# A change to a kernel

A Trainium2 kernel in Tile. Each change is traced through the code before it is run; then its result is given, and at the end why.

## The inputs

From the reference program:

~~~python
D_MODEL = 1024
BATCH = 1
SEQ = 1024
DEPTH = 1
CHUNK = 64
D_MIX = D_MODEL
GDN_HEADS = 4
GDN_HEAD_DIM = 128
GDN_WIDTH = GDN_HEADS * GDN_HEAD_DIM
SC_WIDTH = D_MIX - GDN_WIDTH
SC_GROUPS = 8
GDN_CONV = 4
SC_CONV = 3
D_FF = -(-8 * D_MODEL // (3 * 256)) * 256
RMS_EPS = 1e-6
L2_EPS = 1e-6
Q_OFF = 0
K_OFF = GDN_WIDTH
V_OFF = 2 * GDN_WIDTH
Z_OFF = 3 * GDN_WIDTH
A_OFF = 4 * GDN_WIDTH
BETA_OFF = A_OFF + GDN_HEADS
SCB_OFF = BETA_OFF + GDN_HEADS
SCC_OFF = SCB_OFF + SC_WIDTH
SCH_OFF = SCC_OFF + SC_WIDTH
D_IN = SCH_OFF + SC_WIDTH
kernel_name = "hybrid_gdn_shortconv_adaln_block"
_drawn_inputs = setup_inputs
def setup_inputs(seed: int = 0) -> dict:
    key = jax.random.key(seed)
    ks = jax.random.split(key, 20)
    f32 = jnp.float32
    nrm = lambda k, shape, scale: jax.random.normal(k, shape, f32) * scale
    dt = jnp.exp(jax.random.uniform(ks[8], (DEPTH, GDN_HEADS), f32, math.log(1e-3), math.log(1e-1)))
    return {
        "x": nrm(ks[0], (BATCH, SEQ, D_MODEL), 1.0),
        "c": nrm(ks[1], (BATCH, D_MODEL), 1.0),
        "w_ada": nrm(ks[2], (DEPTH, D_MODEL, 6 * D_MODEL), 0.5 * D_MODEL ** -0.5),
        "b_ada": nrm(ks[3], (DEPTH, 6 * D_MODEL), 0.02),
        "norm1_w": 1.0 + nrm(ks[4], (DEPTH, D_MODEL), 0.02),
        "w_in": nrm(ks[5], (DEPTH, D_MODEL, D_IN), D_MODEL ** -0.5),
        "conv_qkv_w": nrm(ks[6], (DEPTH, GDN_CONV, 3 * GDN_WIDTH), GDN_CONV ** -0.5),
        "A_log": jnp.log(jax.random.uniform(ks[7], (DEPTH, GDN_HEADS), f32, 1.0, 16.0)),
        "dt_bias": dt + jnp.log(-jnp.expm1(-dt)),
        "gdn_norm_w": 1.0 + nrm(ks[9], (DEPTH, GDN_HEAD_DIM), 0.02),
        "conv_short_w": nrm(ks[10], (DEPTH, SC_CONV, SC_WIDTH), SC_CONV ** -0.5),
        "w_out": nrm(ks[11], (DEPTH, D_MIX, D_MODEL), D_MIX ** -0.5),
        "norm2_w": 1.0 + nrm(ks[12], (DEPTH, D_MODEL), 0.02),
        "w_gate": nrm(ks[13], (DEPTH, D_MODEL, D_FF), D_MODEL ** -0.5),
        "w_up": nrm(ks[14], (DEPTH, D_MODEL, D_FF), D_MODEL ** -0.5),
        "w_down": nrm(ks[15], (DEPTH, D_FF, D_MODEL), D_FF ** -0.5),
        "norm_f_w": 1.0 + nrm(ks[16], (D_MODEL,), 0.02),
    }
def setup_inputs(seed=0):
    import zlib
    import numpy as np
    out = dict(_drawn_inputs(seed))
    spreads = {}
    factors = {'norm1_w': 5.691, 'gdn_norm_w': 64.0, 'norm2_w': 53.549, 'norm_f_w': 8.744}
    for name, (base, spread) in spreads.items():
        noise = np.random.default_rng([zlib.crc32(name.encode()), seed]).standard_normal(out[name].shape)
        drawn = base * np.exp(spread * noise) if base else spread * noise
        out[name] = __import__('jax').numpy.asarray(drawn.astype(out[name].dtype))
    for name, factor in factors.items():
        out[name] = (out[name] * factor).astype(out[name].dtype)
    return out
~~~

## The kernel

This version passes the check below. Parts that the changes do not touch are left out, as marked.

~~~python
import threading
from contextlib import ExitStack
import concourse.bass as bass
import concourse.tile as tile
from concourse import mybir
from concourse.masks import make_identity
from concourse._compat import with_exitstack
F32 = mybir.dt.float32
F32R = mybir.dt.float32r
BF16 = mybir.dt.bfloat16
AF = mybir.ActivationFunctionType
ALU = mybir.AluOpType
PSUM = bass.MemoryType.PSUM
DRAM = bass.MemoryType.DRAM
P = 128
HEAT = (4, 12, 16)
DMA_T = (1.8, 0.9)
D = 1024
KB = 8
NT = 8
HT = 512
NF = 22
# ... lines 23 to 34 left out
HOLD = dict(pe=0.0, dve=0.12, act=0.12, sp=0.0, pool=0.0)
# ... lines 36 to 39 left out
CHUNKS = [(0, 4), (4, 4), (8, 3)]
STEPS = (("X", "A11", "B11", True), ("Y", "A12", "B21", True), ("X", "S2", "T2", False), ("Z", "S1", "T1", True),
         ("X", "S3", "T3", False), ("Z", "S4", "B22", False), ("X", "A22", "T4", False))
STEPSD = STEPS[:4] + (STEPS[5], STEPS[4], STEPS[6])
A_IX = {n: i for i, n in enumerate(("A11", "A12", "S2", "S1", "S4", "S3", "A22"))}
B_IX = {n: i for i, n in enumerate(("T1", "T2", "T3", "T4", "B11", "B21", "B22"))}
# ... lines 46 to 66 left out
):
# ... lines 68 to 84 left out
    PE, DVE, ACT, POOL, SP = (Ordered(n, e) for n, e in (
# ... lines 86 to 92 left out
    def nm(s):
        n_id[0] += 1
        return f"{s}_{n_id[0]}"
    xs, outs = x[0], out[0]
    wout = w_out[0]
    wgate, wup, wdown = w_gate[0], w_up[0], w_down[0]
    cst = ctx.enter_context(tc.tile_pool(name="cst", bufs=1))
    hp_ = ctx.enter_context(tc.tile_pool(name="hp", bufs=1))
    wst = ctx.enter_context(tc.tile_pool(name="wst", bufs=1))
    psp = ctx.enter_context(tc.tile_pool(name="psp", bufs=1, space=PSUM))
    drp = ctx.enter_context(tc.tile_pool(name="drp", bufs=1, space=DRAM))
    class Banks:
        def __init__(self, ids):
            self.ids, self.i = ids, 0
        def get(self, name="ps"):
            b = self.ids[self.i % len(self.ids)]
            self.i += 1
            return psp.tile([P, HT], F32, name=nm(name), tag=f"b{b}")
# ... lines 111 to 120 left out
    x2_scr = drp.tile([NT, P, D], F32, name="x2_scr", tag="x2_scr")
    x2t_scr = drp.tile([KB, P, HT], F32, name="x2t_scr", tag="x2t_scr")
    c_scr = drp.tile([P, D], F32, name="c_scr", tag="c_scr")
    am_scr = drp.tile([NF // 2, 7, P, HT], F32, name="am_scr", tag="am_scr")
    bm = {(j, n): drp.tile([P, HT], F32, name=nm("bm"), tag=f"bm_{j}_{n}") for j in range(NF // 2) for n in B_IX}
# ... lines 126 to 143 left out
    def cyclic(tag, n, shape, dtype):
        i = cyc[tag] = cyc.get(tag, -1) + 1
        return wst.tile(list(shape), dtype, name=nm(tag), tag=f"{tag}{i % n}", bufs=1)
# ... lines 147 to 159 left out
    def dma(out, in_):
        SP.dma_start(out=out, in_=in_)
# ... lines 162 to 168 left out
    H = [[None, None] for _ in range(KB)]
    def h_slot(k, hf):
        return hp_.tile([P, 2, HT], F32R, name=nm(f"h{k}_{hf}"), tag=f"H{k}_{hf}")
    def split(raw, hi, lo, eng, hi_eng=ACT):
        cpy(hi_eng, hi, raw)
        eng.tensor_tensor(lo, raw, hi.bitcast(F32), ALU.subtract)
# ... lines 175 to 197 left out
        for _ in range(n):
# ... lines 199 to 225 left out
    for i, t in enumerate(x0):
        rs, s0, s1 = rs0[:, i:i + 1], st0[:, 2 * i:2 * i + 1], st0[:, 2 * i + 1:2 * i + 2]
# ... lines 228 to 244 left out
        def tile(self, pool, shape, dtype, name, need=()):
            if self.sim.cur is not None:
                self.sim.request(["slot", self, need])
            t0, i = self.slots.pop(0)
            t = pool.tile(list(shape), dtype, name=nm(name), tag=f"{self.tag}{i}", bufs=1)
            self.sim.own(t, self, i, t0)
            return t
        def take(self, ids):
            self.slots = [s for s in self.slots if s[1] not in ids]
    class Sim:
# ... lines 255 to 293 left out
        def region(self, ap):
# ... lines 295 to 304 left out
            lo = hi = f0
# ... lines 306 to 380 left out
        def either(self, ways):
            req = ["op", [[e, self.cost(e, op, a, k), None] for e, op, _, a, k in ways], 0]
            self.request(req)
            eng, _, call, a, k = ways[req[2]]
# ... lines 385 to 393 left out
        def data_time(self, aps):
            t = 0.0
            for ap in aps:
                name, p0, p1, f0, f1, _ = self.region(ap)
# ... lines 398 to 423 left out
        def run(self):
            while True:
# ... lines 426 to 446 left out
                _, t, _, way, task = min((c_ for c_ in cand if c_[3][0] == eng and c_[1] <= t0 + HOLD.get(eng, 0.0)), key=lambda c_: c_[:3])
# ... lines 448 to 461 left out
    ct = cst.tile([P, 656], F32, name="ct", tag="ct")
# ... lines 463 to 479 left out
    for t, at in [(x0[0], 8.9), (x0[1], 9.8), (x0[2], 7.4), (x0[3], 8.4), (dgx[2], 10.2), (dgx[3], 11.1), (rs0, 10.7)] + [(cols_a, 5.0), (nb1, 9.7), (c_act, 4.0), (c_bc, 7.2)]:
# ... lines 481 to 505 left out
    def mm(out_, lhsT, rhs, start=True, stop=True):
        PE.matmul(out_, lhsT, rhs, start=start, stop=stop)
# ... lines 508 to 562 left out
    def h_make(k, h, ps, first=None):
# ... lines 564 to 586 left out
        for _ in range(HEAT[2]):
# ... lines 588 to 643 left out
    def ab_phase(hf):
        sim.wait(lambda: "wab" in done and H[KB - 1][0] is not None and (hf == 0 or "h1" in done))
        ps = bank(chb, "ab")
# ... lines 647 to 657 left out
        lo = cst.tile([P, 4, 8], F32, name=nm("ablo"), tag="ablo", bufs=1)
# ... lines 659 to 723 left out
        ps = bank(chb, "RS")
# ... lines 725 to 744 left out
    live = [2]
# ... lines 746 to 748 left out
            t = prs.tile(b1p, [P, 515], F32, "ch")
# ... lines 750 to 809 left out
    def loader():
        sim.wait(lambda: "loads0" in done)
        while todo:
            sim.wait(lambda: any(may(kd_, hv_) for kd_, _, hv_ in todo))
# ... lines 814 to 867 left out
    def ev_o(ps, m):
# ... lines 869 to 872 left out
        if not sq_acc:
            sq_acc.append(wst.tile([P, HT], F32, name=nm("sq"), tag="aacc", bufs=1))
# ... lines 875 to 880 left out
    gates = {}
    def ada():
# ... lines 883 to 885 left out
        for b in range(4):
            for m in range(KB):
                for ch in range(2):
                    cs = slice(ch * HT, (ch + 1) * HT)
# ... lines 890 to 904 left out
        gates[5] = wst.tile([P, D], F32, name=nm("gate"), tag="gate", bufs=1)
        for ch in range(2):
# ... lines 907 to 923 left out
    def decays(hf, h, rows, dec):
        st = sc_[hf]
        at, L, egl = gt("at"), gt("L"), gt("egl", (P, 4, 2))
        WQ = gt("WQ", (P, 4, 256))
# ... lines 928 to 941 left out
    def stage_a(hf, h, dl, T, dec):
# ... lines 943 to 947 left out
        at, L, WQ, egl = (dec[h][n] for n in ("at", "L", "WQ", "egl"))
# ... lines 949 to 963 left out
        bk = gt("bk", (P, 4))
# ... lines 965 to 1007 left out
    def stage_v(hf, h, T):
        sim.wait(lambda: ("v", h, hf) in done and ("L", hf, h) in done and hf in us)
# ... lines 1010 to 1020 left out
    def merge(hf, h, T, XA, DD):
        st, t_ = sc_[hf], T[h]
        u = us[hf]
        L = t_["L"]
# ... lines 1025 to 1041 left out
        DVE.tensor_tensor(t_["L"], t_["kt"], bc2(t_["bk"], P), ALU.mult)
# ... lines 1043 to 1059 left out
    def gdn(hf):
# ... lines 1061 to 1078 left out
        sim.wait(lambda: all(("L", hf, h) in done for h in heads))
# ... lines 1080 to 1116 left out
        for t in range(4):
# ... lines 1118 to 1120 left out
            for cc in range(2):
# ... lines 1122 to 1124 left out
                first, last = hf == t == cc == 0, hf == cc == 1 and t == 3
# ... lines 1126 to 1169 left out
    def output(hf, h, T):
# ... lines 1171 to 1184 left out
        py = bank(chb, "y")
# ... lines 1186 to 1190 left out
        if hf:
            hi, lo = gt("at", (P, HT), F32R), gt("kt", (P, HT), F32R)
# ... lines 1193 to 1204 left out
    def w_unit(k, ch, take, out_):
        r = raw()
        dma(r, wout[k * P:(k + 1) * P, ch * HT:(ch + 1) * HT])
        hi, lo = take()
# ... lines 1209 to 1214 left out
        out_[k] = (hi, lo)
    def load_y(k, hf, take):
# ... lines 1217 to 1219 left out
        hi, lo = take()
# ... lines 1221 to 1231 left out
    def take_lx(n):
        def take():
            sim.wait(lambda: all(("uw", 1, h) in done for h in heads))
            if len(xbd) == 1:
                xbd.append(gp.tile([P, 4, HT], F32R, name="wu", tag="xbd", bufs=1))
# ... lines 1237 to 1248 left out
        for _ in range(2):
# ... lines 1250 to 1254 left out
        for _ in range(4):
# ... lines 1256 to 1259 left out
        for _ in range(2):
            sim.spawn(series, PR["y0"], jobs)
    pools = {}
    def coordinator():
# ... lines 1264 to 1276 left out
        xbd.append(gp.tile([P, 16, P], F32, name="xbd", tag="xbd", bufs=1))
# ... lines 1278 to 1286 left out
        pools["x2"] = tc.tile_pool(name="x2p", bufs=1, side="right", reuse_waits="tile")
        x2p = pools["x2"].__enter__()
        for t in range(NT):
            x2.append(x2p.tile([P, D], F32, name=f"x2_{t}", tag=f"x2_{t}"))
# ... lines 1291 to 1306 left out
    for _ in range(2):
# ... lines 1308 to 1324 left out
    HN = HT // 2
# ... lines 1326 to 1329 left out
        ps = bank_tile(b, "o")
# ... lines 1331 to 1359 left out
        ps = st_[hf] = bank_tile(b, "ss")
# ... lines 1361 to 1363 left out
        ps = st_[hf]
# ... lines 1365 to 1380 left out
    def halves(src, hi, lo, col=None):
# ... lines 1382 to 1402 left out
    def inner_half(a):
        if not fq:
            fq["t"] = gp.tile([P, 2, HT], F32, name="qf12", tag="A0", bufs=1), gp.tile([P, 2, HN], F32, name="qf3", tag="qs0", bufs=1)
        t = fq["t"]
        pa, pb = x2h(4 + a, 0), x2h(6 + a, 0)
        f1, f2, f3 = fq[a] = t[0][:, a, 0:HN], t[0][:, a, HN:HT], t[1][:, a]
        DVE.tensor_tensor(f1, pa[:, HN:HT], pa[:, 0:HN], ALU.subtract)
        DVE.tensor_tensor(f2, pb[:, HN:HT], f1, ALU.subtract)
        DVE.tensor_tensor(f3, pb[:, HN:HT], pa[:, HN:HT], ALU.subtract)
# ... lines 1412 to 1415 left out
    def inner_last(a):
        t = wst.tile([P, 2, HN], F32, name=nm("qt"), tag="aacc", bufs=1)
        DVE.tensor_tensor(t, H[6 + a][0][:, :, 0:HN].bitcast(F32), tq["q2"][:, :, a, :].bitcast(F32), ALU.subtract)
        DVE.tensor_tensor(t[:, 0], t[:, 0], t[:, 1], ALU.add)
        q4 = H[4 + a][0][:, :, HN:HT]
        split(t[:, 0], q4[:, 0], q4[:, 1], DVE, DVE)
    e_raw, e_u = {}, {}
    def early_load():
        e_raw[0, 0] = cst.tile([P, 4, P], F32, name=nm("er"), tag="ct")
# ... lines 1425 to 1428 left out
    def early_cast(n):
        e_u[n] = [hl_t([P, 2, 4, P]) for _ in range(2)]
# ... lines 1431 to 1436 left out
    ps = w_out_t(M_ORD[0], OB[0])
# ... lines 1438 to 1442 left out
    ps = w_out_t(M_ORD[1], OB[1], lambda: row_bc(0, 6))
# ... lines 1444 to 1462 left out
    ps = w_out_t(M_ORD[5], OB[5])
    inner_split(2)
    early_cast(1)
    lows(2)
    ps_o = {i: w_out_t(M_ORD[i], OB[i]) for i in (6, 7)}
    evict(M_ORD[5], ps)
    lows()
    g_ctx.__exit__(None, None, None)
    m_ctx = tc.tile_pool(name="mp", bufs=1, side="left", reuse_waits="tile")
    mp = m_ctx.__enter__()
# ... lines 1473 to 1479 stand in the diff
        def load(self, half):
            p = self.p
            if p == 0:
                t = [mp.tile([P, 4, 2, P], F32, name=nm("R"), tag="gl", bufs=4) for _ in range(2)]
            else:
                R = xq.tile([P, 2, 4, 2, P], F32, name=nm("R"), tag="R", bufs=2)
                t = [R[:, 0], R[:, 1]]
            for q, src in enumerate((wgate, wup)):
# ... lines 1488 to 1494 left out
        def new(self, n):
            S = mp.tile([P, 2, 4, P], F32, name=nm("S"), tag="S0" if self.p > 1 else S_TAG[n], bufs=1)
            self.m[n] = [S[:, 0], S[:, 1]]
            self.both[n] = S
        def sum(self, n, q_, a, b, op):
            if n in self.m:
                pass
            elif n == "S3":
                self.m[n], self.both[n] = self.m["A21"], self.both.get("A21")
            elif n == "S4":
                self.m[n], self.both[n] = self.m["A12"], self.both.get("A12")
            elif n == "S1" and self.p > 1:
                self.m[n], self.both[n] = self.m["S2"], self.both["S2"]
# ... lines 1508 to 1514 left out
        def sum_n(self, n, q_=(0, 1)):
            if self.p > 1 and n in ("S1", "S2"):
                return self.sum(n, q_, *{"S2": ("A22", "S3", ALU.subtract), "S1": ("S2", "A11", ALU.add)}[n])
            self.sum(n, q_, *{"S1": ("A21", "A22", ALU.add), "S2": ("S1", "A11", ALU.subtract),
                          "S3": ("A11", "A21", ALU.subtract), "S4": ("A12", "S2", ALU.subtract)}[n])
        def cast(self, n, q):
            u = slot()
            ACT.copy(u[:, 0], self.m[n][q])
# ... lines 1523 to 1531 left out
        def inner_sums(self, n="A12"):
            g, u = self.m[n]
            L = self.L = mp.tile([P, 4, 2, P], F32, name=nm("L"), tag="L", bufs=1)
            DVE.tensor_tensor(L[:, 0], u[:, 0:2], u[:, 2:4], ALU.add)
            DVE.tensor_tensor(L[:, 1], L[:, 0], g[:, 0:2], ALU.subtract)
            DVE.tensor_tensor(L[:, 3], g[:, 0:2], u[:, 0:2], ALU.subtract)
            DVE.tensor_tensor(L[:, 2], g[:, 2:4], L[:, 1], ALU.subtract)
            Lf = L.rearrange("p s k c -> p (s k) c")
            self.iu = [None] * 4
            self.src = [g, Lf[:, 0:4], Lf[:, 4:8], u[:, 2:4]]
        def inner_cast(self, i):
            u = self.iu[i] = slot()
            ACT.copy(u[:, 0] if i < 3 else u[:, 0, 2:4], self.src[i])
        def inner_low(self, i):
            u = self.iu[i]
            hi, lo = (u[:, 0], u[:, 1]) if i < 3 else (u[:, 0, 2:4], u[:, 1, 2:4])
            DVE.tensor_tensor(lo, self.src[i], hi.bitcast(F32), ALU.subtract)
    n_slot = [0]
    def slot():
# ... lines 1551 to 1554 left out
        return mp.tile([P, 2, 4, P], F32R, name=nm("u"), tag="gl", bufs=4)
    B = {"B11": [H[k][0] for k in range(4)], "B21": [H[k][0] for k in range(4, 8)]}
    for n in ("T1", "T2", "T3", "T4", "B22"):
        B[n] = [None] * 4
    def t_make(n, k, src, col=None):
        t = B[n][k] = h_slot(k + (4 if n == "B22" else 0), 1) if n in ("T1", "B22") else \
            mp.tile([P, 2, HT], F32R, name=nm(n), tag=f"{n}_{k}", bufs=1)
# ... lines 1562 to 1566 left out
    bk = {p: [{n: 6 * p + 2 * j + q for j, n in enumerate("XYZ")} for q in (0, 1)] for p in range(NP)}
    c = {p: {} for p in range(NP)}
    def run(p, s, q_=(0, 1), ks=range(4)):
        b, an, bn, first = STEPS[s]
        if first and 0 in q_:
            for q in (0, 1):
                bk[p][q][b] = bank_tile(bk[p][q][b], "acc")
        for q in q_:
            u, ps = W[p].u[an][q], bk[p][q][b]
            for k in ks:
                x_ = B[bn][k]
                for n, (wi, xi) in enumerate(((0, 0), (0, 1), (1, 0))):
                    pmm(ps, u[:, wi, k, :], x_[:, xi, :], first and k == 0 and n == 0, k == 3 and n == 2, not first)
    iw, ik = {}, {}
    INNER = {"m1": (0, 0, "x"), "m2": (0, 2, "y"), "m5": (1, 0, "z"), "m6": (1, 2, "x"), "m3": (2, 0, "z"), "m7": (2, 2, "x"), "m4": (3, 2, "x")}
    qb = {}
    def new_t(i):
        if i == 1:
            t = mp.tile([P, 2, 2, HN], F32R, name=nm("t1"), tag="S1", bufs=1)
            qb[i] = t[:, 0], t[:, 1]
        else:
            a, b = ((wst, "raw3"), (wst, "raw4")) if i == 2 else ((wst, "aacc"), (cst, "ct"))
# ... lines 1589 to 1598 stand in the diff
                for x in (0, 1):
                    DVE.tensor_tensor(w[:, x], pb[:, x, HN:HT] if i == 2 else pb[:, x, 0:HN], qb[i - 1 if i == 2 else 2][x][:, a].bitcast(F32), ALU.subtract)
            DVE.tensor_tensor(w[:, 0], w[:, 0], w[:, 1], ALU.add)
        if i < 4:
            hi, lo = new_t(i)
# ... lines 1604 to 1610 stand in the diff
            return qb[i][xi][:, k]
        return B["B22"][k + (0 if m in ("m1", "m4") else 2)][:, xi, slice(0, HN) if m in ("m1", "m2") else slice(HN, HT)]
    jw, jk = {}, {}
    def inner2(p, ms):
        if p not in jw:
            x_, z_ = bank_tile(6 * p + 2, "acc"), bank_tile(6 * p + 3, "acc")
            zg, zu = bk[p][0]["Z"], bk[p][1]["Z"]
            jw[p] = {"x": x_[:, 0:HN], "z": z_[:, 0:HN], "m2": zg[:, 0:HN], "m3": zg[:, HN:HT], "m4": zu[:, 0:HN]}
            jk[p] = mp.tile([P, 4, HN], F32, name=nm("L"), tag="L", bufs=1)
        for m in ms:
# ... lines 1621 to 1627 left out
            if m in ("m1", "m5", "m6", "m7"):
                ACT.copy(jk[p][:, {"m1": 0, "m6": 1, "m5": 2, "m7": 3}[m]], d)
    def close_inner2(p):
        (g, u), K = c[p]["u2"], jk[p]
        zg, zu = bk[p][0]["Z"], bk[p][1]["Z"]
        DVE.tensor_tensor(g, g, zg, ALU.add)
        DVE.tensor_tensor(g, g, flat(K[:, 0:2]), ALU.add)
        DVE.tensor_tensor(g[:, HN:HT], g[:, HN:HT], K[:, 2], ALU.add)
        silu(p, "u2")
        DVE.tensor_tensor(u, u, zu, ALU.add)
        DVE.tensor_tensor(u[:, HN:HT], u[:, HN:HT], K[:, 2], ALU.add)
        DVE.tensor_tensor(u.rearrange("p (c n) -> p c n", c=2), u.rearrange("p (c n) -> p c n", c=2),
                          K[:, 3:4].to_broadcast([P, 2, HN]), ALU.add)
    def inner_b(m, k, xi):
        if m in ("m1", "m4"):
            return H[4 + k][0][:, xi, 0:HN] if m == "m1" else H[4 + k][0][:, xi, HN:HT]
        if m in ("m2", "m3"):
            return H[6 + k][0][:, xi, 0:HN] if m == "m2" else H[6 + k][0][:, xi, HN:HT]
        return tq[{"m5": "q1", "m6": "q2", "m7": "q3"}[m]][:, xi, k, :]
    def inner(p, ms):
        if p not in iw:
            x_, yz = bank_tile(bk[p][0]["Y"], "acc"), bank_tile(bk[p][1]["Y"], "acc")
            iw[p] = dict(yz=yz, y=yz[:, 0:HN], z=yz[:, HN:HT], x=x_[:, 0:HN])
        for m in ms:
# ... lines 1652 to 1657 left out
            if m in ("m1", "m5", "m6", "m7"):
                if p not in ik:
                    ik[p] = mp.tile([P, 4, HN], F32, name=nm("L"), tag="L", bufs=1)
                ACT.copy(ik[p][:, {"m1": 0, "m6": 1, "m5": 2, "m7": 3}[m]], iw[p][d])
    def close_inner(p, n):
        (g, u), K, w = c[p][n], ik[p], iw[p]
        DVE.tensor_tensor(g, g, flat(K[:, 0:2]), ALU.add)
        DVE.tensor_tensor(u[:, HN:HT], u[:, HN:HT], K[:, 2], ALU.add)
        DVE.tensor_tensor(g, g, w["yz"], ALU.add)
        DVE.tensor_tensor(u[:, HN:HT], u[:, HN:HT], K[:, 3], ALU.add)
        DVE.tensor_tensor(u[:, 0:HN], u[:, 0:HN], w["x"], ALU.add)
    LATE = {2: lambda: inner_last(0), 3: lambda: inner_last(1)}
    def cc(p, n):
        if p == 0 and n == "p1":
            c[p][n] = [cst.tile([P, HT], F32, name=nm("cc"), tag="ct"),
                       wst.tile([P, HT], F32, name=nm("cc"), tag="aacc", bufs=1)]
        elif p == 0 and n == "u2":
            t = mp.tile([P, 2, HT], F32, name=nm("cc"), tag="L", bufs=1)
# ... lines 1676 to 1679 left out
    def keep(p, n, b):
        cc(p, n)
        for q in (0, 1):
            ACT.copy(c[p][n][q], bk[p][q][b])
    def close(p, n, b):
        for q in (0, 1):
            DVE.tensor_tensor(c[p][n][q], c[p][n][q], bk[p][q][b], ALU.add)
    def silu(p, n):
# ... lines 1688 to 1695 stand in the diff
            d = pend.pop(0)
            if len(d) > 2:
                POOL.dma_start(out=d[0], in_=d[1], accum_op=ALU.add, max_dma_last_dim=2048)
            else:
                dma(*d)
    def store(p, n, t):
        pend.append((am_scr[p, A_IX[n]], t))
    bd = {}
    tb = {}
    n_ring = [0]
    def ring3():
        n_ring[0] += 1
        return wst.tile([P, HT], F32, name=nm("raw"), tag=f"raw{(n_ring[0] - 1) % 3}", bufs=1)
    def turn_load(m):
        tb[m] = ring3()
        dma(tb[m], x2t_scr[m])
    def turn1(m):
        t = ring3()
# ... lines 1714 to 1738 stand in the diff
            for ch in (0, 1):
# ... lines 1740 to 1759 stand in the diff
    def block(p, s):
        w, n = W.get(p), W.get(p + 1)
        last = p == NP - 1
        if s == 0:
            if p > 0:
                o = p - 1
                a12 = c[o]["z5"][1]
                ACT.activation(a12, bk[o][0]["X"], AF.Silu)
# ... lines 1768 to 1774 stand in the diff
                w.sum_n("S2")
                w.mat("S2")
            elif w:
                w.inner_low(2)
                w.inner_low(3)
                w.low("S2", 0)
                w.low("S2", 1)
                act(p - 1, "u2")
        elif s == 1:
            if p < 2:
                keep(p, "p1", "X")
                rest0()
                w.cast("S1", 0)
                w.cast("S1", 1)
            elif w:
                w.sum_n("S4")
                w.sum_n("S1")
                w.mat("S1")
                sums_u2(p - 1)
# ... lines 1794 to 1801 stand in the diff
                w.low("S1", 0)
# ... lines 1803 to 1809 stand in the diff
            else:
                close_inner(p, "p1")
            w.cast("S3", 0)
            silu(p, "p1")
            w.cast("S3", 1)
            w.low("S3", 0)
            w.low("S3", 1)
            act(p, "p1")
            store(p, "A11", c[p]["p1"][0])
            if p == 1:
# ... lines 1820 to 1825 stand in the diff
                w.inner_sums("S4")
                for i in range(4):
                    w.inner_cast(i)
                    w.inner_low(i)
# ... lines 1830 to 1842 stand in the diff
                first_mats(0, "A11", am_scr)
        elif s == 5:
            if p:
                close(p, "z5", "X")
            if n:
                n.cast("A11", 0)
            silu(p, "z5")
            if n:
# ... lines 1851 to 1863 stand in the diff
            if p >= FIRST2:
                close_inner2(p)
            else:
                close(p, "u2", "Z")
            if n and p:
                n.inner_sums()
                n.inner_cast(0)
            elif n:
                n.cast("A12", 0)
            if p < FIRST2:
# ... lines 1874 to 1878 left out
            elif n:
                n.cast("A12", 1)
                n_slot[0] += 2
                n.low("A12", 0)
                n.low("A12", 1)
            if n and p:
                n.inner_cast(2)
                n.inner_cast(3)
                n.sum_n("S3")
                n.sum_n("S2")
            if last:
                act(p, "u2")
                sums_u2(p)
            if last:
# ... lines 1893 to 1904 stand in the diff
    def group(n):
        g = GROUPS[n_grp[0] % 7]
        n_grp[0] += 1
        us = []
        for j in range(n):
            if g[0] == "H":
                h = h_slot(g[1] + j, g[2])
                us.append((h[:, 0, :], h[:, 1, :]))
            else:
                t = hl_t([P, 2, HT]) if g[0] == "hl" else dp.tile([P, 2, HT], F32R, name=nm("wu"), tag="wu", bufs=8)
                us.append((t[:, 0, :], t[:, 1, :]))
# ... lines 1916 to 1921 left out
    def first_mats(i, n, _):
        dm[0, n] = group(4)
        for j, u in enumerate(dm[0, n]):
            split(first_raw[i][:, j], u[0], u[1], DVE)
    W[0].u = {"A11": e_u[0], "A12": e_u[1]}
    for half in (0, 1):
        W[0].load(half)
    for tag, shape, bufs in [(t, [P, 2, 4, P], 1) for t in ("S0", "S1")] + [(f"T2_{k}", [P, 2, HT], 1) for k in range(4)] + [("L", [P, 2, HT], 1)] + \
            [(f"{n}_{k}", [P, 2, HT], 1) for n in ("T3", "T4") for k in range(4)]:
        mp.tile(shape, F32R if tag[0] == "T" else F32, name=nm("room"), tag=tag, bufs=bufs)
    def run0(an, bn, banks, first, order=None, hooks={}):
        order = order or [(q, k) for q in (0, 1) for k in range(4)]
        n_mm = 0
        for q, k in order:
            x_ = B[bn][k]
            for n, (wi, xi) in enumerate(((0, 0), (0, 1), (1, 0))):
                pmm(banks[q], W[0].u[an][q][:, wi, k, :], x_[:, xi, :], first and k == 0 and n == 0, k == 3 and n == 2, not first)
# ... lines 1939 to 1941 left out
    def w_low(n, q):
        low_q.append(lambda: W[0].low(n, q))
    def cast_in(n, q, tag, bufs=1):
        u = mp.tile([P, 2, 4, P], F32R, name=nm("u"), tag=tag, bufs=bufs)
        n_slot[0] += 1
        ACT.copy(u[:, 0], W[0].m[n][q])
        W[0].u.setdefault(n, [None, None])[q] = u
        w_low(n, q)
    W[0].new("S2")
    W[0].new("S1")
    W[0].sum_n("S1")
    W[0].sum_n("S2")
    cast_in("S2", 0, "T4_0")
    cast_in("S2", 1, "T4_1")
    evict(M_ORD[6], ps_o[6])
    W[0].sum_n("S4")
    cast_in("S4", 0, "T4_2")
    cast_in("S4", 1, "T4_3")
# ... lines 1960 to 1971 left out
    bk[0] = [{n: b0[n][q] for n in "XYZ"} for q in (0, 1)]
# ... lines 1973 to 1983 left out
    run0("A12", "B21", b0["Y"], True)
    lows()
    scale(4, 1)
    for k in range(4):
        t_make("B22", k, x2h(4 + k, 1), b2c[:, 4 + k:5 + k])
        scale(5 + k if k < 3 else 0, 1)
        lows()
    run0("S4", "B22", b0["Z"], True, turns)
    keep(0, "p1", "X")
    ACT.activation(warm, ones[:, 0:1], AF.Silu)
    def t1(k):
# ... lines 1995 to 1998 left out
        t_make("T1", k, g0)
    def t2(k):
        tm[k] = raw_t()
        DVE.tensor_tensor(tm[k], x2h(4 + k, 1), x2h(k, 0), ALU.subtract)
        t_make("T2", k, tm[k], b2c[:, 4 + k:5 + k])
    def t3(k):
        g1 = x2h(k, 1)
        DVE.scalar_tensor_tensor(g1, x2h(4 + k, 1), db2[:, k:k + 1], g1, ALU.add, ALU.subtract)
        t_make("T3", k, g1)
    def t4(k):
        DVE.tensor_tensor(tm[k], x2h(4 + k, 0), tm[k], ALU.subtract)
        t_make("T4", k, tm[k])
    for n, make in enumerate((t1, t2, t3, t4)):
        for k in range(4):
            make(k)
            lows(1)
            if k == 0 and n == 1:
                run0("S1", "T1", b0["V"], True, turns)
            elif k == 0 and n == 2:
                run0("S2", "T2", b0["X"], False, turns)
            elif k == 1 and n == 2:
                keep(0, "u2", "X")
            elif k == 0 and n == 3:
                run0("S3", "T3", b0["X"], False, turns)
            elif k == 1 and n == 3:
                c[0]["z5"] = [raw_t(), raw_t()]
                for q in (0, 1):
                    ACT.copy(c[0]["z5"][q], b0["X"][q])
            if n == 1 and k == 2:
                cast_in("S3", 1, "S1")
            if n == 3 and k == 0:
                for q in (0, 1):
                    W[0].cast("A22", q)
                    w_low("A22", q)
# ... lines 2033 to 2040 left out
    run0("A22", "T4", b0["X"], False, turns)
    for q in (0, 1):
        W[1].cast("A11", q)
        W[1].low("A11", q)
        c2, c5 = c[0]["u2"][q], c[0]["z5"][q]
        DVE.tensor_tensor(c2, c2, b0["V"][q], ALU.add)
        DVE.tensor_tensor(c5, c5, b0["V"][q], ALU.add)
    silu(0, "z5")
    W[1].cast("A12", 0)
    W[1].cast("A12", 1)
# ... lines 2051 to 2057 stand in the diff
        silu(0, "p1")
        close(0, "u2", "Z")
        silu(0, "u2")
        act(0, "p1")
# ... lines 2062 to 2075 stand in the diff
                W[p + 1] = Weights(p + 1)
                W[p + 1].load(0)
            if s == 5 and p < NP - 1:
                W[p + 1].load(1)
            if p == NP - 1 and s in (3, 5, 6):
                first_load(*{3: (0, "A11"), 5: (1, "B11"), 6: (2, "A12")}[s])
            if s != 6 or p > 1:
                flush()
            if s == 1 and p > 1:
                keep(p, "p1", "X")
                inner(p, ("m1", "m2", "m5", "m6", "m3"))
            elif s == 2 and p > 1:
# ... lines 2088 to 2091 left out
            elif s == 5 and p >= FIRST2:
                inner2(p, ("m1", "m5", "m2", "m6", "m3", "m4"))
            elif s == 6 and p >= FIRST2:
# ... lines 2095 to 2112 left out
    seq_d = [(ci, s) for ci in range(len(CHUNKS)) for s in range(7)]
    names = [(ci, STEPSD[s][1:3]) for ci, s in seq_d]
    raws = {}
    def load_one(n, q, j):
        if n < len(seq_d):
            ci, ab = names[n]
            f0, nf = CHUNKS[ci]
# ... lines 2120 to 2122 left out
    def split_one(n, q, j):
        if n < len(seq_d):
            ci, ab = names[n]
            nf = CHUNKS[ci][1]
            if j < nf:
                if j == 0:
                    dm[ci, ab[q]] = group(nf)
                u = dm[ci, ab[q]][j]
                split(raws.pop((n, q, j)), u[0], u[1], DVE)
# ... lines 2132 to 2140 left out
    first_load(3, "B21")
    for j in range(4):
        load_pair(-1, j)
    block(NP, 0)
    first_mats(3, "B21", None)
    block(NP, 1)
# ... lines 2147 to 2149 left out
    dq = ctx.enter_context(tc.tile_pool(name="dq", bufs=1, side="right", reuse_waits="tile"))
    xo = [dq.tile([P, D], F32, name=f"xo_{t}", tag=f"xo_{t}") for t in range(NT)]
# ... lines 2152 to 2154 left out
    LASTC = len(CHUNKS) - 1
    ADDS = {"A11": (0, 0), "A12": (0, 0), "S2": (0, 1), "S1": (1, 1), "S4": (0, 1), "S3": (1, 1), "A22": (1, 0)}
    def prod_d(ci, s, i):
        b, an, bn, first = STEPSD[s]
        nf = CHUNKS[ci][1]
        sets = ((2, 3, 6, 7), (4, 5, 0, 1))
        if first:
            bd_[b, i] = bank_tile(sets[(ci + (b != "X")) % 2][i], "dn")
        ps = bd_[b, i]
        sl = slice(i * P, (i + 1) * P)
        for j in range(nf):
            a, u = dm[ci, an][j], dm[ci, bn][j]
            for m, (ai, ui) in enumerate(((0, 0), (0, 1), (1, 0))):
                pmm(ps, a[ai][:, sl], u[ui], first and j == 0 and m == 0, j == nf - 1 and m == 2, not first)
        return ps
    def add_out(ci, s, i, ps):
        an = STEPSD[s][1]
# ... lines 2172 to 2183 stand in the diff
        ACT.activation(junk, xo[t][:, cs], AF.Square, scale=1.0 / 32.0, accum_out=st[:, ch:ch + 1])
        if an in ("A12", "S3"):
            POOL.tensor_scalar(st[:, ch:ch + 1], st[:, ch:ch + 1], EPS, None, ALU.add)
            if t >= NT - 2:
                DVE.tensor_tensor(xo[t][:, cs], xo[t][:, cs], nfb[:, cs], ALU.mult)
        elif t >= NT - 2:
            if t == NT - 1:
                final(t - 1, (0,))
            ACT.activation(st[:, 2:3], st[:, 0:1], AF.Sqrt, bias=st[:, 1:2], scale=1.0)
            if t == NT - 1:
                DVE.reciprocal(st[:, 3:4], st[:, 2:3])
        else:
            POOL.tensor_tensor(st[:, 2:3], st[:, 0:1], st[:, 1:2], ALU.add)
            rsqrt_pow(st[:, 3:4], st[:, 2:3], 1)
    def final(t, chs=(1, 0)):
        for ch in chs:
            cs = slice(ch * HT, (ch + 1) * HT)
            dst = outs[t * P:(t + 1) * P, cs]
            if t >= NT - 2 and ch == 1:
                ACT.activation(xo[t][:, cs], xo[t][:, cs], AF.Copy, scale=fst[t][:, 3:4])
                (ACT if t == NT - 1 else SP).dma_start(out=dst, in_=xo[t][:, cs])
            else:
                DVE.scalar_tensor_tensor(xo[t][:, cs], xo[t][:, cs], fst[t][:, 3:4], nfb[:, cs], ALU.mult, ALU.mult)
                dma(dst, xo[t][:, cs])
    slots = [(n, i) for n in range(len(seq_d) - 2) for i in range(4)]
    n5, n6 = len(seq_d) - 2, len(seq_d) - 1
    slots += [(n5, 0), (n5, 1), (n6, 0), (n5, 2), (n6, 1), (n5, 3), (n6, 2), (n6, 3)]
    adds, finals = [], []
    def settle(k):
        while adds and adds[0][0] <= k:
            _, (ci, s, i), ps = adds.pop(0)
            add_out(ci, s, i, ps)
            if ci == LASTC and STEPSD[s][1] in ("S4", "A22"):
                t = 4 * ADDS[STEPSD[s][1]][0] + i
                if t != NT - 2:
                    finals.append((k + 2, t))
# ... lines 2220 to 2231 stand in the diff
            prep_load(NP - 2 + (n == 9), ring)
        settle(k)
        split_pair(n, i)
        if n in (8, 10) and i == 0:
            prep_gate(NP - 2 + (n == 10))
        if n in (8, 10) and i == 2:
            prep_sums(NP - 2 + (n == 10), ring)
        if n in (9, 11) and i == 0:
# ... lines 2240 to 2243 left out
    for _, t in finals:
# ... lines 2245 to 2266 left out
    same = (i // 64) == (j // 64)
# ... lines 2268 to 2276 left out
def kernel(**inputs):
# ... lines 2278 to 2283 left out
    for name in _ARGS:
        a = _np.ascontiguousarray(laid[name])
        arrays[f"in_{name}_dram"] = a
        args.append(nc.dram_tensor(f"in_{name}_dram", a.shape, mybir.dt.from_np(a.dtype), kind="ExternalInput").ap())
    args.append(nc.dram_tensor("out_0_dram", (1, 1024, 1024), F32, kind="ExternalOutput").ap())
# ... lines 2289 to 2292 left out
~~~

## The check

Each version is built for the chip and then run in the instruction-level simulator with its race detector on. The run must end, and the outputs must be finite and agree with the reference within bounds. A version can fail by a data race, a semaphore race, a deadlock, NaN or inf, wrong values, a read of memory that it has not written, or a refusal by the build. The simulator fills memory that was never written with NaN and refuses most reads of bytes that still belong to an earlier tile. Tile gives a tile its slot at its first write; tiles of one tag take their slots in the order in which the code first writes them, while other ready work may be reordered; a deadlock over slots is found when the kernel is built. The race detector takes semaphore waits and drains, with what follows from them, as order. Queue order serves between TensorE's matmuls and transposes, except in the row-tile case below; on another engine it does not order a compute instruction's write after an earlier compute instruction's read, whatever the distance. It also counts as data races, when nothing orders them, two engines on one PSUM bank and 32-partition quadrant, reads included; two matmuls from different row tiles of one tiling mode into one bank and quadrant; and two Pool instructions in which different Q7 cores both read or both write the same 16 partitions, the cores being counted from each operand's start partition. A wait on an engine's compute instruction covers its earlier compute instructions. Most reads of SBUF or PSUM bytes last written under another tensor's name are refused, padding included.

## Change 1, to the kernel above

~~~diff
--- before.py
+++ after.py
@@ -1473,7 +1473,7 @@
     xq = None
     NP = NF // 2
     S_TAG = {"S2": "S0", "S1": "S1"}
-    FIRST2 = 4
+    FIRST2 = 3
     class Weights:
         def __init__(self, p):
             self.p, self.m, self.both = p, {}, {}
@@ -1589,10 +1589,10 @@
             qb[i] = tuple(pl.tile([P, 2, HN], F32R, name=nm("t"), tag=tag, bufs=1) for pl, tag in (a, b))
         return qb[i]
     def inner_t(i):
-        L = mp.tile([P, 4, HN], F32, name=nm("L"), tag="L", bufs=1)
+        L = [ring3().rearrange("p (x n) -> p x n", x=2) for _ in range(2)]
         for a in (0, 1):
             pa, pb = B["B22"][a][:, :, :].bitcast(F32), B["B22"][2 + a][:, :, :].bitcast(F32)
-            w = L[:, 2 * a:2 * a + 2]
+            w = L[a]
             if i in (1, 3):
                 DVE.tensor_tensor(w, (pa if i == 1 else pb)[:, :, HN:HT], pa[:, :, 0:HN] if i == 1 else pa[:, :, HN:HT], ALU.subtract)
             else:
@@ -1604,7 +1604,7 @@
         for a in (0, 1):
             q = B["B22"][a][:, :, HN:HT]
             h_, l_ = (hi[:, a], lo[:, a]) if i < 4 else (q[:, 0], q[:, 1])
-            split(L[:, 2 * a], h_, l_, DVE)
+            split(L[a][:, 0], h_, l_, DVE)
     def inner_b2(m, k, xi):
         i = {"m5": 1, "m6": 2, "m7": 3}.get(m)
         if i:
@@ -1688,8 +1688,6 @@
         ACT.activation(c[p][n][0], c[p][n][0], AF.Silu)
     def act(p, n):
         DVE.tensor_tensor(c[p][n][0], c[p][n][1], c[p][n][0], ALU.mult)
-    def act_neg(out_, u, g):
-        DVE.scalar_tensor_tensor(out_, u, -1.0, g, ALU.mult, ALU.mult)
     pend = []
     def flush():
         while pend:
@@ -1714,25 +1712,45 @@
         DVE.transpose(t, tb[m])
         for dst, src in rows_of(t, m, 1):
             pend.append((dst, src))
-    PARTS = (("b11", 0, 0), ("b12", 0, 1), ("b21", 1, 0), ("b22", 1, 1))
-    def down_part(j, i):
-        _, fi, ch = PARTS[i]
-        return wdown[(2 * j + fi) * P:(2 * j + fi + 1) * P, ch * HT:(ch + 1) * HT], gates[5][:, ch * HT:(ch + 1) * HT]
+    NRAW = 8
+    def quarter(j, i):
+        fi, ch = divmod(i, 2)
+        return wdown[(2 * j + fi) * P:(2 * j + fi + 1) * P, ch * HT:(ch + 1) * HT]
+    def row(i):
+        return gates[5][:, i % 2 * HT:(i % 2 + 1) * HT]
     def load_one_part(j, i):
         bd[i] = j, ring3()
-        dma(bd[i][1], down_part(j, i)[0])
-    def gate_one(i):
+        dma(bd[i][1], quarter(j, i))
+    def part_of(i):
         j, t = bd[i]
-        row = down_part(j, i)[1]
+        if j < NRAW:
+            neg = t
+        else:
+            DVE.tensor_tensor(t, t, row(i), ALU.mult)
+            neg = ring3() if i in (0, 3) else None
         if i in (0, 3):
-            DVE.tensor_tensor(t, t, row, ALU.mult)
+            ACT.mul(neg, t, -1.0)
+        if i == 0:
+            pend.append((bm[j, "T1"], neg))
+        elif i == 1:
+            pend.append((bm[j, "T3"], t))
+            pend.append((bm[j, "T1"], t, 1))
+        elif i == 3:
+            pend.append((bm[j, "T2"], neg))
+            pend.append((bm[j, "T3"], neg, 1) if j >= NRAW else (bm[j, "T3"], neg))
         else:
-            DVE.scalar_tensor_tensor(t, t, -1.0, row, ALU.mult, ALU.mult)
-        for n in (("B11", "T1", "T2"), ("T3",), ("B21", "T4"), ("B22",))[i]:
-            pend.append((bm[j, n], t))
-        for n in ((), ("T1", "T2"), (), ("T3", "T2"))[i]:
-            pend.append((bm[j, n], t, 1))
-        if i == 3:
+            pend.append((bm[j, "T4"], t))
+        if j >= NRAW and i != 1:
+            pend.append((bm[j, {0: "B11", 2: "B21", 3: "B22"}[i]], t))
+    def part_sums(j, n):
+        b12, b21 = quarter(j, 1), quarter(j, 2)
+        if n == 0 and j < NRAW:
+            pend.extend([(bm[j, "T4"], b21), (bm[j, "T1"], b12, 1)])
+        elif n == 1:
+            if j < NRAW:
+                pend.append((bm[j, "T3"], b12, 1))
+            pend.append((bm[j, "T2"], bm[j, "T1"], 1))
+        elif n == 2:
             pend.append((bm[j, "T4"], bm[j, "T2"], 1))
     def prep_load(j, get):
         for fi in (0, 1):
@@ -1740,20 +1758,16 @@
                 bd[fi, ch] = get()
                 dma(bd[fi, ch], wdown[(2 * j + fi) * P:(2 * j + fi + 1) * P, ch * HT:(ch + 1) * HT])
     def prep_gate(j):
-        for fi, ch in ((0, 0), (0, 1), (1, 0), (1, 1)):
-            t = bd[fi, ch]
-            if (fi, ch) == (1, 0):
-                DVE.scalar_tensor_tensor(t, t, -1.0, gates[5][:, ch * HT:(ch + 1) * HT], ALU.mult, ALU.mult)
-            else:
-                DVE.tensor_tensor(t, t, gates[5][:, ch * HT:(ch + 1) * HT], ALU.mult)
+        for (fi, ch) in ((0, 0), (0, 1), (1, 0), (1, 1)):
+            DVE.tensor_tensor(bd[fi, ch], bd[fi, ch], row(ch), ALU.mult)
     def prep_sums(j, get):
         b11, b12, b21, b22 = bd[0, 0], bd[0, 1], bd[1, 0], bd[1, 1]
         t1 = get()
         t2_ = wst.tile([P, HT], F32, name=nm("bt"), tag="aacc", bufs=1)
         t4 = cst.tile([P, HT], F32, name=nm("bt"), tag="ct")
-        DVE.tensor_tensor(t1, b11, b12, ALU.subtract)
-        DVE.tensor_tensor(b12, b22, b12, ALU.subtract)
-        DVE.tensor_tensor(t2_, b22, t1, ALU.add)
+        DVE.tensor_tensor(t1, b12, b11, ALU.subtract)
+        DVE.tensor_tensor(b12, b12, b22, ALU.subtract)
+        DVE.tensor_tensor(t2_, t1, b22, ALU.subtract)
         DVE.tensor_tensor(t4, b21, t2_, ALU.add)
         for n, t in (("T1", t1), ("T3", b12), ("T2", t2_), ("T4", t4), ("B11", b11), ("B21", b21), ("B22", b22)):
             pend.append((bm[j, n], t))
@@ -1768,7 +1782,7 @@
                 if w and p > 1:
                     w.cast("S2", 0)
                     w.cast("S2", 1)
-                act_neg(a12, bk[o][1]["X"], a12)
+                DVE.tensor_tensor(a12, bk[o][1]["X"], a12, ALU.mult)
                 store(o, "A12", a12)
             if p == 1:
                 w.sum_n("S1")
@@ -1794,8 +1808,8 @@
             if p > 0:
                 o = p - 1
                 a11, s1, a21 = c[o]["p1"][0], c[o]["p1"][1], c[o]["u2"][0]
-                DVE.scalar_tensor_tensor(a11, s1, -1.0, a11, ALU.mult, ALU.subtract)
-                DVE.scalar_tensor_tensor(a21, c[o]["z5"][1], -1.0, a11, ALU.mult, ALU.subtract)
+                DVE.tensor_tensor(a11, a11, s1, ALU.subtract)
+                DVE.tensor_tensor(a21, c[o]["z5"][1], a11, ALU.add)
                 store(o, "S2", a11)
                 store(o, "S4", a21)
             if p == 1:
@@ -1803,7 +1817,8 @@
                 w.low("S1", 1)
                 w.sum_n("S3")
             if 1 < p < NP:
-                gate_one(0)
+                part_of(0)
+                part_sums(p - 2, 0)
         elif s == 2:
             if p < 2:
                 close(p, "p1", "Y")
@@ -1820,6 +1835,8 @@
                 w.sum_n("S4")
             if 3 <= p:
                 turn1(p - 3)
+            if p == 3:
+                inner_t(4)
         elif s == 3:
             keep(p, "u2", "X")
             if p >= FIRST2:
@@ -1830,13 +1847,17 @@
                 w.iu2 = w.iu
             else:
                 w.mat("S4")
-            if p in (2, 3):
-                inner_t(2 * p - 3)
+            if p == 2:
+                inner_t(1)
         elif s == 4:
             keep(p, "z5", "Z")
             w.mat("A22")
             if p > 1:
-                gate_one(1)
+                if last:
+                    part_of(1)
+                else:
+                    part_of(3)
+                    part_sums(p - 2, 1)
             if p == 2:
                 inner_t(2)
             if last:
@@ -1851,13 +1872,16 @@
                 n.cast("A11", 1)
                 n.low("A11", 0)
                 n.low("A11", 1)
-            act_neg(c[p]["z5"][0], c[p]["z5"][1], c[p]["z5"][0])
+            act(p, "z5")
             store(p, "A22", c[p]["z5"][0])
+            if last:
+                part_of(3)
+                part_sums(p - 2, 1)
+                part_of(2)
             if p > 1:
-                gate_one(2)
-                gate_one(3)
-            if p == 3:
-                inner_t(4)
+                part_sums(p - 2, 2)
+            if p == 2:
+                inner_t(3)
             if last:
                 first_mats(1, "B11", None)
         elif s == 6:
@@ -1893,12 +1917,14 @@
                 first_mats(2, "A12", am_scr)
     def sums_u2(p):
         a11, a21, a22, s1, s3 = c[p]["p1"][0], c[p]["u2"][0], c[p]["z5"][0], c[p]["p1"][1], c[p]["u2"][1]
-        DVE.tensor_tensor(s1, a22, a21, ALU.subtract)
-        DVE.tensor_tensor(s3, a11, a21, ALU.subtract)
+        DVE.tensor_tensor(s1, a21, a22, ALU.add)
+        DVE.tensor_tensor(s3, a21, a11, ALU.subtract)
         store(p, "S1", s1)
         store(p, "S3", s3)
     def down_src(n, j):
-        return am_scr[j, A_IX[n]] if n in A_IX else bm[j, n]
+        if n in A_IX:
+            return am_scr[j, A_IX[n]]
+        return quarter(j, {"B11": 0, "B21": 2, "B22": 3}[n]) if n[0] == "B" and j < NRAW else bm[j, n]
     dm = {}
     GROUPS = [("H", 0, 0), ("H", 0, 1), ("H", 4, 0), ("H", 4, 1), ("hl",), ("wu",), ("wu",)]
     n_grp = [0]
@@ -2051,7 +2077,7 @@
     n_slot[0] += 2
     W[1].low("A12", 0)
     W[1].low("A12", 1)
-    act_neg(c[0]["z5"][0], c[0]["z5"][1], c[0]["z5"][0])
+    act(0, "z5")
     store(0, "A22", c[0]["z5"][0])
     def rest0():
         close(0, "p1", "Y")
@@ -2062,14 +2088,17 @@
         dma(am_scr[0, A_IX["A11"]], c[0]["p1"][0])
         act(0, "u2")
         a11, a21, a22, s1, s3 = c[0]["p1"][0], c[0]["u2"][0], c[0]["z5"][0], c[0]["p1"][1], c[0]["u2"][1]
-        DVE.tensor_tensor(s1, a22, a21, ALU.subtract)
-        DVE.tensor_tensor(s3, a11, a21, ALU.subtract)
+        DVE.tensor_tensor(s1, a21, a22, ALU.add)
+        DVE.tensor_tensor(s3, a21, a11, ALU.subtract)
         store(0, "S1", s1)
         store(0, "S3", s3)
     for p in range(1, NP):
         for s in range(7):
-            for i in {0: (0,), 3: (1,), 4: (2, 3)}.get(s, ()) if p > 1 else ():
-                load_one_part(p - 2, i)
+            if p > 1 and s in (0, 3):
+                load_one_part(p - 2, 1 if p == NP - 1 and s else s)
+            if p == NP - 1 and s == 4:
+                load_one_part(p - 2, 3)
+                load_one_part(p - 2, 2)
             if 3 <= p and s == 1:
                 turn_load(p - 3)
             if s == 3 and p < NP - 1:
@@ -2172,12 +2201,20 @@
         hf, ch = ADDS[an]
         t = 4 * hf + i
         cs = slice(ch * HT, (ch + 1) * HT)
+        if ci == 0 and an in ("A11", "S2", "S1", "A22"):
+            ACT.copy(xo[t][:, cs], ps)
+            return
         if ci == LASTC and an == "A22" and t == NT - 1:
             DVE.reciprocal(fst[t - 1][:, 3:4], fst[t - 1][:, 2:3])
         DVE.tensor_tensor(xo[t][:, cs], xo[t][:, cs], ps, ALU.add)
         if ci == LASTC and an == "A22" and t == NT - 1:
             final(t - 1, (1,))
-        if ci < LASTC or an not in ("A12", "S4", "S3", "A22"):
+        if an not in ("A12", "S4", "S3", "A22"):
+            return
+        if ci == 1:
+            DVE.tensor_tensor(xo[t][:, cs], xo[t][:, cs], gates[5][:, cs], ALU.mult)
+            POOL.dma_start(out=xo[t][:, cs], in_=x2_scr[t][:, cs], accum_op=ALU.add)
+        if ci < LASTC:
             return
         st = fst[t]
         junk = dp.tile([P, HT], BF16, name=nm("jf"), tag="jf", bufs=2)
@@ -2220,12 +2257,8 @@
     for k, (n, i) in enumerate(slots):
         ci, s = seq_d[n]
         ps = prod_d(ci, s, i)
-        adds.append((k + (4 if n == 0 else 1), (ci, s, i), ps))
+        adds.append((k + 1, (ci, s, i), ps))
         load_pair(n, i)
-        if n == 0:
-            dma(xo[i], x2_scr[i])
-        if n == 2:
-            dma(xo[4 + i], x2_scr[4 + i])
         if n == 7 and i == 0:
             dma(nfb, norm_f_w.partition_broadcast(P))
         if n in (7, 9) and i == 0:
~~~

### Trace

**Step 1, the hunks in order.**
- `FIRST2` 4→3: pair 3 takes `inner2`, `inner_sums("S4")` and `close_inner2`.
- `inner_t`: scratch moves from tag `L` to two `ring3()` tiles (tags raw0 to raw2).
- `act_neg` goes; A12 and A22 keep their sign.
- `part_of`, `part_sums`: for j < 8, T1 to T4 come from raw w_down and DRAM accumulates; `row(i)` gates only j ≥ 8.
- `prep_gate`, `prep_sums`: signs turned.
- `block` s=0, 1: A12, S2 and S4 signs; s=1, 4, 5: new calls.
- `block` s=2: `inner_t(4)` at p=3; `inner_t(1)`, `(2)`, `(3)` all move to p=2.
- `sums_u2`, `rest0`: signs. `down_src`: raw B11, B21, B22 from `wdown`.
- Main loop: `load_one_part` at s=0 and s=3, with more at p=10.
- `add_out`: a copy in chunk 0; gate and x2 accumulate in chunk 1. The x2 loads into `xo` and the delay of 4 go.

**Step 2, algebra.** Do the new signs agree? Stored S1 = a21+a22. Stored S2 = `a11 - s1`, which is −(S1−A11). S4 = A12 + that. S3 = `a21 - a11`. Operands: T1 = b12−b11, T2 = T1−b22, T3 = b12−b22, T4 = b21+T2. S2·T2 and S3·T3 each carry two turned signs, and A22·T4 carries the minus that bank X needs. `sums_u2(p - 1)` reads a11 in `block(p,1)` before `DVE.tensor_tensor(a11, a11, s1, ALU.subtract)`, so S3 sees the old a11. Consistent.

**Step 3, raw parts.** Trip p=2, j=0: `part_of(0)` negates b11 and queues T1; `part_sums(0,0)` queues T4←b21 and T1+=b12. At s=4: T2←−b22, T3←−b22, T3+=b12, T2+=T1. At s=5: T4+=T2. All four totals match step 2. Trip p=10, j=8: T1←−b11, B11; T3←b12, T1+=b12; T2←−b22, T3+=−b22, B22; T2+=T1; T4←b21, B21; T4+=T2. Every `bm` that `down_src` returns is written: B11, B21 and B22 for j=8 here, j=9 and 10 by `prep_sums`. B12 is not an operand.

**Step 4, gate.** Are the scales mixed? Chunks (0,4), (4,4) are j=0..7, raw; chunk (8,3) is gated. `add_out` multiplies at ci=1 on A12, S4, S3, A22. By `ADDS` these are the last adds of (0,0), (0,1), (1,1), (1,0). The first adds at ci=0 are A11, S2, S1, A22, exactly the copy list, so `xo` is written before it is read. x2 is then added by `POOL.dma_start(... accum_op=ALU.add)`, SBUF destination, same dtype, which the Trainium skill's DMA page ties to GpSimd. Closed.

**Step 5, inner terms with FIRST2=3.** Pair 3 needs `qb[1..3]` and the altered B22 quarter. `inner_t(1)` runs in block(2,3), `(2)` in block(2,4), `(3)` in block(2,5), `(4)` in block(3,2). Pair 2's full B22 product is step index 5, before `inner_t(4)` overwrites HN:HT in program order. `inner2(3, ...)` starts at s=5. Shapes: `ring3().rearrange("p (x n) -> p x n", x=2)` is [P,2,256], matching `w[:, x]`. Closed.

**Step 6, ring at p=2.** Three tags, one buffer each. Queued reads stay in `pend` until the next iteration's `flush()`. Number allocations from 0: `load_one_part(0,0)` is 0; `load_one_part(0,3)` is 1; `inner_t(1)` takes 2 and 3 (slot 0); `inner_t(2)` takes 4 (slot 1) and 5. Tile 4 takes the slot of tile 1, whose two reads were queued by `part_of(3)` just before and are issued only at s=5. Is that a cycle? The blocked write is on DVE; the reads are SP transfers needing only the earlier `ACT.mul`. Ahead of them on SP is `W[3].load(1)`, whose slot's visible users, the S4 and A22 `mat` calls, precede `inner_t(2)`; the half-to-name mapping is not printed. On the printed lines DVE simply waits, so no cycle is shown.

**Step 7, ring at p=3.** `inner_t(3)` took 6 and 7. Then: s=0 `load_one_part(1,0)` is 8 (slot 2). s=1 `turn_load(0)` is 9 (slot 0). block(3,2): `turn1(0)` does `t = ring3()`, 10 (slot 1), and queues `pend.append((dst, src))` with src inside t. Then the added `if p == 3: inner_t(4)` takes 11 (slot 2) and 12 (slot 0). Tile 8 was flushed at s=2 and tile 9 was read by the transpose, so both are free. At s=3 the loop top runs `load_one_part(p - 2, ...)` with 3: allocation 13, slot 1, the slot of tile 10.

Has tile 10 been read by then? Its reads sit in `pend`. The s=3 iteration issues `dma(bd[i][1], quarter(j, i))` first and calls `flush()` after the weight loads. Both go through `dma`, which is `SP.dma_start`. So the load into slot 1 must wait until tile 10 is released, and tile 10 is released only after its store, which stands later on the same SP issuer. The distance is fixed (turn1, two scratch tiles, load: +3), whatever the ring's starting count.

**Step 8, does anything break this cycle?** SP is built with `Ordered(n, e)`; its body is left out, but the name says that an engine's instructions keep the code's order. Then the load waits on a store behind it. If order is not imposed, Tile could issue the ready store first. No flush is printed between block(3,2) and the load; lines 2095 to 2112 are not shown.

**Step 9, other trips.** p=4..9: load 0, turn_load, turn1, load 3 at offsets 0, 1, 2, 3; load 3 meets tile 0, flushed at s=2. p=10: negative copy at 2, turn1 at 3, loads at 4, 5, 6; load 6 meets turn1's tile, flushed at s=3; the last copy at 7 meets load 4, flushed at s=5. Only p=3, with its two extra allocations, wraps onto an unissued store.

**Step 10, weighing.** Algebra, gates and DRAM sums close. The certain printed fact is the SP load preceding the SP store that must free its slot at p=3, s=3. With SP held to code order, the build should find a slot deadlock; the unprinted `Ordered` body leaves room for a pass.

Verdict before the run: it deadlocks (chance of passing: 25 in 100).

### Result

The version deadlocked.

~~~text
DeadlockException: Deadlock detected!
Tile raw_1193_6613 (needed by I-6614, InstDMACopy from kernel.py::80) is waiting for a slot of tag 'raw1' of pool 'wst' (bufs=1); all of that tag's slots are held by raw_1190_6599.
If the tiles on a line above must be live at the same time, raise bufs= for their tag or give some of them another tag.
  line 2322, in kernel: with tile.TileContext(nc) as tc:
~~~

## Trying a fix

Step 7 found it. `raw_1190_6599` is allocation 10, the tile of `turn1(0)`; `inner_t(4)` names 1191 and 1192; `raw_1193_6613` is allocation 13, whose load is I-6614. A repair must issue the queued store before that load, without another tile.

~~~diff
--- before.py
+++ after.py
@@ -2095,4 +2095,6 @@
     for p in range(1, NP):
         for s in range(7):
+            if p == 3 and s == 3:
+                flush()
             if p > 1 and s in (0, 3):
                 load_one_part(p - 2, 1 if p == NP - 1 and s else s)
~~~

The early `flush()` puts the transpose's stores ahead of the load on SP; they need only `turn_load(0)` and DVE work that is already written, so slot raw1 comes free. No tile is added and the ring keeps its order. Trips 4 to 10 hold by step 9. What may still show is a fault hidden until now: the earlier `new_t(3)` on tags `aacc` and `ct`, or the new accumulates in `add_out`. Those outweigh the risk of the patch. Chance of passing: 73 in 100.

The patched version passed the check.

The run confirms that issuing the queued stores first removes the deadlock; the patched version was not run on a chip. It cures the fault and keeps the whole change. It gives up some freedom on SP: at p=3, s=3 the w_down load and `W[4].load(0)` now follow all the stores in `pend`, the A11 store included. The try says that a repair must issue the queued store before that load; that is too strict. Calling `inner_t(4)` in the s=3 block would also cut the distance to one, by the count, and so give the load another slot.

## Why change 1 failed

The rule is the check's slot order together with SP keeping code order: a load cannot wait for a slot that only a later SP store frees. The `Ordered` body is not printed, but the refusal bears it out. Before the change `inner_t` took its scratch from tag `L`, so the s=3 load came one `ring3()` call after `turn1` and took another slot.

On a chip. The build stops while the instructions are being ordered, so no program exists and nothing reaches a chip.

On a chip. The build stops while the instructions are being ordered, so no program exists and nothing reaches a chip.

The trace in hindsight. Step 7 decided it, and the refusal settles step 8's guess about the left-out `Ordered` body.

Step 1, "`inner_t(1)`, `(2)`, `(3)` all move to p=2": false. `inner_t(2 * p - 3)` already gave `inner_t(1)` at p=2, and `inner_t(2)` stood there; only `(3)` moved.

Step 9, "Only p=3, with its two extra allocations, wraps onto an unissued store": false. By step 6, `inner_t(2)` at p=2 takes tile 1's slot while its two reads are unissued. There a DVE write waits, not an SP load. The patched version keeps that reuse and passed, so it makes no cycle.

To carry over. When a change adds allocations to a shared ring whose stores are queued and flushed later, find for each queued tile the tile that takes its slot, one ring size later. Check that the queued store does not stand behind that tile's first write, whether in the order of the issuing engine or through what the store waits for.
